# A change to a kernel

A Trainium2 kernel in raw Bass. Each change is traced through the code before it is run; then its result is given, and at the end why.

## The inputs

From the reference program:

~~~python
D_MODEL = 1024
BATCH = 1
SEQ = 512
DEPTH = 1
DEC_BATCH = 1
DEC_SEQ = 512
PAST_LEN = 128
GRID_W = 64
HEAD_DIM = 64
N_Q_HEADS = 8
N_KV_HEADS = 2
Q_GROUP = N_Q_HEADS // N_KV_HEADS
ATTN_W = N_Q_HEADS * HEAD_DIM
KV_W = N_KV_HEADS * HEAD_DIM
LRU_W = D_MODEL - ATTN_W
LRU_BLOCKS = 8
LRU_BLOCK_DIM = LRU_W // LRU_BLOCKS
CONV_W = 4
LRU_C = 8.0
N_EXPERTS = 16
EXPERT_CAPACITY_FACTOR = 2
D_EXPERT = D_MODEL
Q_BLOCK = 128
ROPE_THETA = 10000.0
EPS = 1e-6
IN_W = ATTN_W + 2 * KV_W + 2 * LRU_W
kernel_name = "hybrid_gqa_rglru_ec_moe_encoder"
_drawn_inputs = setup_inputs
def setup_inputs(seed: int = 0) -> dict:
    key = jax.random.key(seed)
    ks = jax.random.split(key, 20)
    f32 = jnp.float32
    nrm = lambda k, shape, s: jax.random.normal(k, shape, f32) * s
    u = jax.random.uniform(ks[12], (DEPTH, 2, LRU_W), f32, minval=0.9, maxval=0.999)
    a_base = u ** (1.0 / LRU_C)
    lam = jnp.log(a_base) - jnp.log1p(-a_base)
    return {
        "x_prompt": nrm(ks[0], (BATCH, SEQ, D_MODEL), 1.0),
        "x_sample": nrm(ks[1], (DEC_BATCH, DEC_SEQ, D_MODEL), 1.0),
        "norm1_g": 1.0 + nrm(ks[2], (DEPTH, D_MODEL), 0.02),
        "w_in": nrm(ks[3], (DEPTH, D_MODEL, IN_W), D_MODEL ** -0.5),
        "q_norm_g": 1.0 + nrm(ks[4], (DEPTH, HEAD_DIM), 0.02),
        "k_norm_g": 1.0 + nrm(ks[5], (DEPTH, HEAD_DIM), 0.02),
        "conv_w": nrm(ks[6], (DEPTH, CONV_W, LRU_W), CONV_W ** -0.5),
        "conv_b": nrm(ks[7], (DEPTH, LRU_W), 0.02),
        "lru_w_r": nrm(ks[8], (DEPTH, 2, LRU_BLOCKS, LRU_BLOCK_DIM, LRU_BLOCK_DIM), LRU_BLOCK_DIM ** -0.5),
        "lru_b_r": nrm(ks[9], (DEPTH, 2, LRU_W), 0.02),
        "lru_w_i": nrm(ks[10], (DEPTH, 2, LRU_BLOCKS, LRU_BLOCK_DIM, LRU_BLOCK_DIM), LRU_BLOCK_DIM ** -0.5),
        "lru_b_i": nrm(ks[11], (DEPTH, 2, LRU_W), 0.02),
        "lru_lambda": lam,
        "w_out": nrm(ks[13], (DEPTH, D_MODEL, D_MODEL), D_MODEL ** -0.5),
        "norm2_g": 1.0 + nrm(ks[14], (DEPTH, D_MODEL), 0.02),
        "router_w": nrm(ks[15], (DEPTH, D_MODEL, N_EXPERTS), D_MODEL ** -0.5),
        "exp_w_gate": nrm(ks[16], (DEPTH, N_EXPERTS, D_MODEL, D_EXPERT), D_MODEL ** -0.5),
        "exp_w_up": nrm(ks[17], (DEPTH, N_EXPERTS, D_MODEL, D_EXPERT), D_MODEL ** -0.5),
        "exp_w_down": nrm(ks[18], (DEPTH, N_EXPERTS, D_EXPERT, D_MODEL), D_EXPERT ** -0.5),
    }
def setup_inputs(seed=0):
    import zlib
    import numpy as np
    out = dict(_drawn_inputs(seed))
    spreads = {}
    factors = {'norm1_g': 3.412,
     'q_norm_g': 8.0,
     'k_norm_g': 8.0,
     'lru_b_r': 8.0,
     'lru_b_i': 7.82,
     'norm2_g': 3.828}
    for name, (base, spread) in spreads.items():
        noise = np.random.default_rng([zlib.crc32(name.encode()), seed]).standard_normal(out[name].shape)
        drawn = base * np.exp(spread * noise) if base else spread * noise
        out[name] = __import__('jax').numpy.asarray(drawn.astype(out[name].dtype))
    for name, factor in factors.items():
        out[name] = (out[name] * factor).astype(out[name].dtype)
    return out
~~~

## The kernel

This version passes the check below. Parts that the changes do not touch are left out, as marked.

~~~python
from contextlib import ExitStack
import concourse.bass as bass
from concourse import mybir
F32 = mybir.dt.float32
F32R = mybir.dt.float32r
U32 = mybir.dt.uint32
ALU = mybir.AluOpType
ACT = mybir.ActivationFunctionType
AX_X = mybir.AxisListType.X
P = 128
SEQS = 2
GRID_W = 64
ROPE_THETA = 10000.0
EPS = 1e-6
LRU_C = 8.0
CONV_LEFT = 2
def layer_program(nc, x0, x1, norm1_g, w_in, q_norm_g, k_norm_g, conv_w, conv_b, lru_w_r, lru_b_r,
                  lru_w_i, lru_b_i, lru_lambda, w_out, norm2_g, router_w, w_gate, w_up, w_down,
                  rope_cos, rope_sin, y):
    S, D = x0.shape[1], x0.shape[2]
    T = SEQS * S
    NB = T // P
    BPS = S // P
    KC = D // P
    HD = q_norm_g.shape[1]
    LRU_W = lru_lambda.shape[2]
    CT = LRU_W // P
    ATTN_W = D - LRU_W
    HQ = ATTN_W // HD
# ... lines 30 to 34 left out
    E = router_w.shape[2]
    CAP = 2 * S // E
    assert SEQS * CAP == P and HD * 2 == P
    h2_rows = nc.dram_tensor("h2_rows", (T, D), F32, kind="Internal").ap()
    GW = 256
    XR0, GATE0 = QKV, QKV + LRU_W
    GROUPS = [("xr", 0, XR0), ("xr", 2, XR0 + GW), ("qkv", 2 * GW, 2 * GW), ("qkv", 0, 0), ("qkv", GW, GW),
# ... lines 42 to 46 left out
    sem = lambda name: ctx.enter_context(nc.semaphore(name))
    base = -(-nc.sbuf_base // 64) * 64
    K = 1024
    def at(name, offset, shape, dt):
# ... lines 51 to 58 stand in the diff
    root1 = small[:, 16:24]
# ... lines 60 to 66 stand in the diff
    hT_hi = at("hT_hi", R1, [P, KC, T], F32R)
    hT_lo = at("hT_lo", R1 + 32 * K, [P, KC, T], F32R)
    w_raw = at("w_raw", R1 + 64 * K, [P, KC, GW], F32)
    w_hi = at("w_hi", R1 + 72 * K, [P, 2, KC, GW], F32R)
    w_lo = at("w_lo", R1 + 88 * K, [P, 2, KC, GW], F32R)
    XP = S + TAPS - 1
# ... lines 73 to 82 left out
    mult = [at(f"mult{d}", R3 + (16 + 16 * d) * K, [P, T], F32) for d in range(2)]
# ... lines 84 to 97 left out
    NH = HQ + KVH
# ... lines 99 to 114 left out
    pairs = [R6 + 12 * K + 6 * K * i for i in range(BPS)] + [R1 + 120 * K + 512]
    q_pair = [at(f"q_pair{i}", o, [P, HQ, 2, HD], F32) for i, o in enumerate(pairs)]
    k_pair = [at(f"k_pair{i}", o + 4 * K, [P, KVH, 2, 2, HD], F32) for i, o in enumerate(pairs)]
# ... lines 118 to 130 stand in the diff
        R1 + 64 * K + 8 * K * k for k in range(2)]
    wo_hi = [at(f"wo_hi{k}", o, [P, D], F32R) for k, o in enumerate(wo_at)]
    wo_lo = [at(f"wo_lo{k}", o + 4 * K, [P, D], F32R) for k, o in enumerate(wo_at)]
    wo_raw = [at(f"wo_raw{k}", o + 4 * K, [P, D], F32) for k, o in enumerate(wo_at)]
# ... lines 135 to 144 stand in the diff
    RAW0 -= RAW0 % 64
    raw_gate = at("raw_gate", RAW0, [P, 4, 2, D], F32)
    raw_down = at("raw_down", R1 + 64 * K, [P, 4, 2, D], F32)
    raw_up = at("raw_up", R1 + 96 * K, [P, 4, 2, D], F32)
    SPLIT = 6
    e_hi = at("e_hi", R1 + 8 * K, [P, SPLIT, D], F32R)
    e_lo = at("e_lo", R1 + 32 * K, [P, SPLIT, D], F32R)
    xs = at("xs", R1 + 56 * K, [P, 2, D], F32)
    xsT_hi = at("xsT_hi", SM, [P, 2, KC, P], F32R)
    xsT_lo = at("xsT_lo", SM + 8 * K, [P, 2, KC, P], F32R)
    silu = at("silu", SM + 16 * K, [P, D], F32)
    hid = at("hid", SM + 20 * K, [P, D], F32)
    hidT_hi = at("hidT_hi", SM + 24 * K, [P, KC, P], F32R)
# ... lines 158 to 164 stand in the diff
    g1_loaded, vec_loaded = sem("g1_loaded"), sem("vec_loaded")
    pool_ready, ident_zeroed = sem("pool_ready"), sem("ident_zeroed")
# ... lines 167 to 171 left out
    vec_t, vec_copied = sem("vec_t"), sem("vec_copied")
# ... lines 173 to 185 left out
    scores_done, max_done, exp_done, recip_done, prob_done = (
        sem("scores_done"), sem("max_done"), sem("exp_done"), sem("recip_done"), sem("prob_done"))
    probT_done, probT_hi_done, probT_lo_done = sem("probT_done"), sem("probT_hi_done"), sem("probT_lo_done")
    pv_done, mixA_hi_done, mixA_lo_done = sem("pv_done"), sem("mixA_hi_done"), sem("mixA_lo_done")
    consts3_loaded, mixL_hi_done, mixL_lo_done = sem("consts3_loaded"), sem("mixL_hi_done"), sem("mixL_lo_done")
    wo_loaded = [sem(f"wo_loaded{k}") for k in range(KC)]
    wo_hi_done, wo_lo_done = sem("wo_hi_done"), sem("wo_lo_done")
    xa_loaded = sem("xa_loaded")
    outproj_done, x2_done, sumsq2_done, root2_done, h2_done = (
# ... lines 195 to 204 stand in the diff
    row_hi, row_lo, row_used = sem("row_hi"), sem("row_lo"), sem("row_used")
    idx_copied, xs_loaded, xsT_done, xsT_hi_done, xsT_lo_done = (
        sem("idx_copied"), [sem(f"xs_loaded{i}") for i in range(2)], sem("xsT_done"), sem("xsT_hi_done"), sem("xsT_lo_done"))
# ... lines 208 to 214 left out
        before = sum(GROUPS[i][0] == kind for i in range(g))
# ... lines 216 to 226 left out
    LRU_AT = {}
# ... lines 228 to 256 left out
        first = [step for step in LRU_AT.get(n, []) if step[0] == "scan"]
# ... lines 258 to 266 left out
    HEADS = SEQS * HQ
    UNITS = HEADS * BPS
# ... lines 269 to 274 left out
        first = 3 + 7 * i
# ... lines 276 to 280 left out
    WO_EARLY = 6
# ... lines 282 to 301 left out
    def pair_cols(head):
        kv = head % HQ // (HQ // KVH)
        first = 2 * HD * kv + (HD if head % 2 == 0 else 0)
        return slice(first, first + 2 * HD)
    def v_of(v):
# ... lines 307 to 318 stand in the diff
                    for n in range(P // BD):
                        sp.dma_start(bd_raw[n * BD:(n + 1) * BD, 2 * d + m, n * BD:(n + 1) * BD],
# ... lines 321 to 359 left out
        sp.dma_start(g2b[:, :], norm2_g[0:1, :].to_broadcast([P, D])).then_inc(consts3_loaded, 16)
        sp.dma_start(router[:, :, :], router_w[0].rearrange("(k p) e -> p k e", p=P)).then_inc(consts3_loaded, 16)
        sp.wait_ge(pv_done, UNITS)
        def load(raw, i, w, e, loaded):
            sp.dma_start(raw[:, i, :, :], w[0, e, 2 * i * P:2 * (i + 1) * P, :].rearrange("(r p) n -> p r n", p=P)
                         if isinstance(e, int) else
# ... lines 366 to 372 stand in the diff
                    load(raw_gate, i, w_gate, 0, gate_loaded)
            if b:
                c = b - 1
# ... lines 376 to 394 stand in the diff
        def step_loads(e, first=False):
            for i in range(4):
                if first and i == 2:
                    for p in range(2):
                        sp.wait_ge(xs_loaded[p], 16)
# ... lines 400 to 414 left out
    def _(pool):
# ... lines 416 to 462 left out
        for kind, n in attn:
            if kind == "split_lo" and n >= 2 * WO_EARLY:
                i, cols = (n - 2 * WO_EARLY) // 2, slice(n % 2 * S, (n % 2 + 1) * S)
                pool.wait_ge(mixL_hi_done, n - 2 * WO_EARLY + 1)
                pool.tensor_tensor(mixL_lo[:, i, cols], lru_out[:, i, cols], mixL_hi[:, i, cols].bitcast(F32), ALU.subtract).then_inc(mixL_lo_done, 1)
            elif kind == "slot" and 0 <= n - 1 < UNITS:
                u = n - 1
# ... lines 470 to 482 stand in the diff
        for e in range(4):
# ... lines 484 to 493 stand in the diff
            pool.wait_ge(ys_done, e + 2)
            pool.sem_inc(scatter_ready, 1)
            pool.indirect_dma_start(y, bass.IndirectOffsetOnAxis(ap=idx_now[:, 2:3], axis=0), ys[:, :], None, compute_op=ALU.add).then_inc(scattered, 16)
            pool.wait_ge(scattered, e * 16 + 16)
            pool.sem_inc(ys_free, 1)
        pool.sem_inc(ys_free, 1)
        with pool.Fori(0, (E - 4) // 2) as pair:
            e = pair * 2
# ... lines 502 to 514 stand in the diff
            if kind == "square":
                if n == 0:
# ... lines 517 to 520 left out
                act.activation(qk_sq[:, n % 2, :], qkv[:, n, 0:QK], ACT.Square).then_inc(qk_sq_done, 1)
# ... lines 522 to 524 left out
            elif kind == "hi":
# ... lines 526 to 530 left out
                for copy in range(2):
                    ins = act.activation(k_pair[i][:, :, 0, copy, :].bitcast(F32R),
# ... lines 533 to 616 left out
        for kind, n in attn:
# ... lines 618 to 636 left out
            elif kind == "slot":
# ... lines 638 to 649 left out
                if u < UNITS:
                    if u == 0:
                        act.wait_ge(gated, SEQS * CT)
                    act.wait_ge(max_done, u + 1)
                    if u >= PROB_SLOTS:
                        act.wait_ge(probT_done, BPS * ((u - PROB_SLOTS) // BPS + 1))
                    act.activation(prob[:, u % PROB_SLOTS, :], bank[:, u % 2, :], ACT.Exp, bias=row_stat[:, 0, u:u + 1],
                                   accum_out=row_stat[:, 1, u:u + 1]).then_inc(exp_done, 1)
# ... lines 658 to 684 stand in the diff
            if isinstance(row, int) and 16 <= row < 19:
                act.wait_ge(row_used, row - 11)
            elif not isinstance(row, int) or row >= SPLIT:
                act.wait_ge(row_used, first + back if back >= 0 else first - -back)
            act.activation(e_hi[:, (8 * m + j) % SPLIT, :], raw[:, j // 2, j % 2, :], ACT.Copy).then_inc(row_hi, inc)
        def turn_hi(out, done, count, out_done):
# ... lines 691 to 696 left out
        def results(e):
            act.wait_ge(ys_free, e + 1)
            act.activation(ys[:, :], bank[:, 4:6, :].rearrange("p a b -> p (a b)"), ACT.Copy,
                           scale=gate_all[:, e:e + 1] if isinstance(e, int) else gate_all[:, bass.ds(e, 1)]).then_inc(ys_done, 1)
        def step_hi(e, parity):
# ... lines 702 to 705 left out
            for j in range(8):
                hi_row(n, 1, raw_down, down_loaded, (e + 1) * 16, j)
                if j == 5:
                    act.wait_ge(hid_done, e + 1)
# ... lines 710 to 718 stand in the diff
        turn_hi(xsT_hi[:, 1, :, :], xsT_done, 2, xsT_hi_done)
        for j in range(8):
# ... lines 721 to 745 left out
    def _(pe):
# ... lines 747 to 751 left out
        for step in steps:
            kind, arg = step[0], step[1:]
            if kind == "normalise":
# ... lines 755 to 760 left out
                for h in range(2):
                    for k in range(4):
                        ins = pe.transpose(bank[:, 4 + 2 * (b % 2) + h, k * P:(k + 1) * P],
# ... lines 764 to 771 stand in the diff
                what, c0, _ = GROUPS[g]
                if g == 0 and j % 2 == 0:
# ... lines 774 to 779 left out
                if what == "qkv":
                    for i in range(2):
                        tok = slice((2 * j + i) * P, (2 * j + i + 1) * P)
                        for k in range(KC):
                            ins = product(bank[:, j, i * GW:(i + 1) * GW], hT_hi[:, k, tok], hT_lo[:, k, tok],
                                          wh[:, k, :], wl[:, k, :], k == 0, k == KC - 1)
                else:
                    ch = slice((j % 2) * P, (j % 2 + 1) * P)
                    tok = slice((j // 2) * S, (j // 2 + 1) * S)
                    for k in range(KC):
                        ins = product(bank[:, j, :], wh[:, k, ch], wl[:, k, ch], hT_hi[:, k, tok], hT_lo[:, k, tok],
                                      k == 0, k == KC - 1)
                ins.then_inc(proj_done, 1)
            elif kind == "gates":
# ... lines 794 to 798 left out
                for m in range(2):
                    for s in range(SEQS):
                        tok = slice(s * S, (s + 1) * S)
                        ins = product(bank[:, 4 + 2 * m + s, :], bd_hi[:, 2 * d + m, :], bd_lo[:, 2 * d + m, :],
                                      xc_hi[:, tok], xc_lo[ct][:, tok], True, True)
                ins.then_inc(gates_done, 1)
        def transposes(out_bank, pieces, done):
# ... lines 806 to 812 stand in the diff
                if k < ATTN_W // P:
                    pe.wait_ge(mixA_lo_done, k + 1)
# ... lines 815 to 821 stand in the diff
            return ins
        for kind, n in attn:
# ... lines 824 to 836 left out
            elif kind == "slot":
# ... lines 838 to 854 left out
                if 0 <= v < UNITS:
                    head, kc = divmod(v, BPS)
                    pair, s = head // 2, head // HQ
                    if kc == 0 and head % 2 == 0 and pair:
                        pe.wait_ge(mixA_lo_done, pair if pair < PAIRS_ONE_BANK else pair - 1)
                    pe.wait_ge(v_lo_done, 1)
                    pe.wait_ge(v_zeroed, 2)
                    pe.wait_ge(probT_lo_done, v + 1)
# ... lines 863 to 905 stand in the diff
                    cols = slice(h * 512, (h + 1) * 512)
                    ins = product(bank[:, first_bank + h, :], l_hi[:, j, :], l_lo[:, j, :], e_hi[:, slot, cols], e_lo[:, slot, cols],
                                  j == 0, j == 7)
                ins.then_inc(row_used, inc_last if j == 7 else 1)
        def turn_tokens(loaded, parity):
            pe.wait_ge(xs_loaded[parity], loaded)
            for h in range(2):
                transposes(6 + h, [xs[:, parity, (4 * h + i) * P:(4 * h + i + 1) * P] for i in range(4)], xsT_done)
        def turn_hidden(e):
            pe.wait_ge(hid_done, e + 1)
            for h in range(2):
# ... lines 917 to 923 stand in the diff
        rows(0, 2, 2, xsT_hi[:, 0, :, :], xsT_lo[:, 0, :, :], {})
        def step_pe(e, parity, more):
            n = (e + 1) * 24
            other = 1 - parity
            def hidden():
                pe.wait_ge(xsT_lo_done, e * 2 + 4)
# ... lines 930 to 951 left out
    def _(dve):
        own = [0]
        def link(ins):
            own[0] += 1
            ins.then_inc(dve_step, 1)
            dve.wait_ge(dve_step, own[0])
# ... lines 958 to 1006 left out
        for step in steps:
            kind, arg = step[0], step[1:]
            if kind == "normalise":
# ... lines 1010 to 1019 left out
                if b < NB:
# ... lines 1021 to 1025 left out
                    dve.scalar_tensor_tensor(out=x_norm[:, b % 2, :], in0=x_nat[:, b, :], scalar=rstd1[:, b:b + 1],
                                             in1=g1b[:, :], op0=ALU.mult, op1=ALU.mult).then_inc(xn_ready, 1)
                if b and b != BPS:
                    empty_turned(b - 1)
            elif kind == "w_lo":
                g, = arg
                dve.wait_ge(whi_done, g + 1)
                dve.tensor_tensor(w_lo[:, g % 2, :, :], w_raw[:, :, :], w_hi[:, g % 2, :, :].bitcast(F32),
# ... lines 1034 to 1040 stand in the diff
                link(dve.tensor_scalar(sp_neg, lam, -1.0, None, ALU.mult))
                dve.tensor_tensor(sp_abs, lam, sp_neg, ALU.max).then_inc(sp_abs_done, 1)
                dve.tensor_scalar(sp_pos, sp_neg, 0.0, None, ALU.max)
                dve.wait_ge(sp_exp_done, 1)
                link(dve.tensor_scalar(sp_den, sp_exp, 2.0, None, ALU.add))
# ... lines 1046 to 1106 left out
        for kind, n in attn:
# ... lines 1108 to 1115 left out
            elif kind == "slot":
# ... lines 1117 to 1126 left out
                if 0 <= u - 1 < UNITS:
                    dve.wait_ge(exp_done, u)
                    dve.reciprocal(row_stat[:, 2, u - 1:u], row_stat[:, 1, u - 1:u]).then_inc(recip_done, 1)
                if 0 <= t < UNITS:
                    dve.wait_ge(probT_hi_done, t + 1)
                    dve.tensor_tensor(probT_lo[:, t % BPS, :], bank[:, 2 + t % BPS, :], probT_hi[:, t % BPS, :].bitcast(F32),
                                      ALU.subtract).then_inc(probT_lo_done, 1)
# ... lines 1134 to 1187 stand in the diff
            dve.tensor_tensor(e_lo[:, slot, :], raw[:, j // 2, j % 2, :], e_hi[:, slot, :].bitcast(F32), ALU.subtract).then_inc(row_lo, inc)
        def turn_lo(out, hi, hi_done, count, done):
            for h in range(2):
                dve.wait_ge(hi_done, count + (h + 1))
                dve.tensor_tensor(out[:, 4 * h:4 * h + 4, :], bank[:, 6 + h, :].rearrange("p (k t) -> p k t", k=4),
                                  hi[:, 4 * h:4 * h + 4, :].bitcast(F32), ALU.subtract).then_inc(done, 1)
# ... lines 1194 to 1247 left out
    S, D = inputs["x_prompt"].shape[1:]
# ... lines 1249 to 1257 left out
~~~

## The check

Each version is built for the chip and then run in the instruction-level simulator with its race detector on. The run must end, and the outputs must be finite and agree with the reference within bounds. A version can fail by a data race, a semaphore race, a deadlock, NaN or inf, wrong values, a read of memory that it has not written, or a refusal by the build. The simulator fills memory that was never written with NaN and refuses most reads of bytes that still belong to an earlier tile.

## Change 1, to the kernel above

~~~diff
--- before.py
+++ after.py
@@ -51,8 +51,9 @@
         return nc.alloc_sbuf_tensor_at(name, shape, dt, offset=base + offset)
     ident = at("ident", 0, [P, P], F32)
     small = at("small", 512, [P, 256], F32)
-    vec_rows = at("vec_rows", 1536, [44, P], F32)
-    vecs = at("vecs", 2048, [P, 44], F32)
+    VECS = 44 + D // P
+    vec_rows = at("vec_rows", 1536, [VECS, P], F32)
+    vecs = at("vecs", 2048, [P, VECS], F32)
     SM = 2560
     eps = small[:, 0:1]
     sumsq1 = small[:, 8:16]
@@ -60,7 +61,7 @@
     rstd1 = small[:, 24:32]
     sp_neg, sp_abs, sp_exp, sp_den, sp_z, sp_z2, sp_p, sp_pos = (small[:, 32 + 8 * i:40 + 8 * i] for i in range(8))
     lru_c, neg_c, neg_2c = (small[:, 96 + 8 * i:104 + 8 * i] for i in range(3))
-    V_CONVW, V_CONVB, V_BR, V_BI, V_LAM = 0, 16, 20, 28, 36
+    V_CONVW, V_CONVB, V_BR, V_BI, V_LAM, V_G2 = 0, 16, 20, 28, 36, 44
     lru_out = at("lru_out", SM, [P, CT, T], F32)
     qkv = at("qkv", SM + 16 * K, [P, NB, QKV], F32)
     R1 = SM + 40 * K
@@ -118,13 +119,14 @@
     assert R6 + 36 * K + 768 <= nc.sbuf_usable_end - base
     assert QK * 4 == 2560 and VW * NB * 4 == 10 * K
     QUIET = R1 + 48 * K
-    h2T = at("h2T", QUIET, [P, 2, KC, P], F32)
+    x2T = at("x2T", QUIET, [P, 2, KC, P], F32)
     g2b = at("g2b", QUIET + 8 * K, [P, D], F32)
     router = at("router", QUIET + 12 * K, [P, KC, E], F32)
     R5 = QUIET + 12 * K + 512
     aff_e = at("aff_e", R5, [P, NB, E], F32)
-    aff_pad = at("aff_pad", R5 + 512, [P, BPS, 48], F32)
-    aff_stat = at("aff_stat", R5 + 512 + 768, [P, 3, NB], F32)
+    aff = at("aff", R5 + 512, [P, NB, E], F32)
+    aff_stat = at("aff_stat", R5 + 1024, [P, 4, NB], F32)
+    x2_stat = at("x2_stat", R5 + 1024 + 128, [P, 4, NB], F32)
     mixL_hi = at("mixL_hi", R1 + 32 * K, [P, CT, T], F32R)
     mixL_lo = at("mixL_lo", SM, [P, CT, T], F32R)
     wo_at = [SM + 16 * K + 8 * K * k for k in range(3)] + [R1 + 102 * K + 8 * K * k for k in range(3)] + [
@@ -135,10 +137,12 @@
     x_again = at("x_again", R1 + 80 * K, [P, D], F32)
     x2 = at("x2", R1 + 84 * K, [P, 2, D], F32)
     h2 = at("h2", R1 + 92 * K, [P, 2, D], F32)
-    aff_work = at("aff_work", R1, [48, 2, S], F32)
-    top_val = at("top_val", R1 + 4 * K, [48, CAP], F32)
-    top_idx = at("top_idx", R1 + 4 * K + 256, [48, CAP], U32)
-    stacked = at("stacked", R1 + 4 * K + 512, [E, 2, P], F32)
+    FINDS, QUADS = 2, 4
+    work = at("work", R1 + 128 * K, [P, FINDS, S], F32)
+    stacked = at("stacked", R1 + 132 * K, [E, 2, P], F32)
+    top_val = at("top_val", R1 + 133 * K, [P, FINDS * 8], F32)
+    top_idx = at("top_idx", R1 + 133 * K + 64, [P, FINDS * 8], U32)
+    first_row = small[:, 123:124]
     idx_all = at("idx_all", SM - 256, [P, E], U32)
     gate_all = at("gate_all", SM - 128, [P, E], F32)
     RAW0 = nc.sbuf_usable_end - base - 32 * K
@@ -158,7 +162,7 @@
     hidT_lo = at("hidT_lo", SM + 28 * K, [P, KC, P], F32R)
     ys = at("ys", SM + 32 * K, [P, D], F32)
     idx_now = at("idx_now", SM + 36 * K, [P, 4], U32)
-    assert RAW0 >= R1 + 128 * K
+    assert RAW0 >= R1 + 133 * K + 128
     assert R3 + 36 * K <= nc.sbuf_usable_end - base, (R3 + 36 * K, nc.sbuf_usable_end - base)
     bank = nc.alloc_psum_tensor("bank", [P, 8, 512], F32)
     x_loaded = [sem(f"x_loaded{b}") for b in range(NB)]
@@ -195,10 +199,13 @@
         sem("outproj_done"), sem("x2_done"), sem("sumsq2_done"), sem("root2_done"), sem("h2_done"))
     x2_stored = [sem(f"x2_stored{i}") for i in range(2)]
     h2_stored = [sem(f"h2_stored{i}") for i in range(2)]
-    h2T_done, h2T_out, logits_done = sem("h2T_done"), sem("h2T_out"), sem("logits_done")
-    aff_shifted, aff_exp_done, aff_done, affT_done = sem("aff_shifted"), sem("aff_exp_done"), sem("aff_done"), sem("affT_done")
-    stacked_done, stackedT_done, routed = sem("stacked_done"), sem("stackedT_done"), sem("routed")
-    pad_zeroed = sem("pad_zeroed")
+    x2T_done, x2T_out, logits_done, router_done = sem("x2T_done"), sem("x2T_out"), sem("logits_done"), sem("router_done")
+    root_bias_done = sem("root_bias_done")
+    aff_shifted, aff_exp_done, aff_done, affT_done, affT_out = (
+        sem("aff_shifted"), sem("aff_exp_done"), sem("aff_done"), sem("affT_done"), sem("affT_out"))
+    top_done, found, vals_stacked, idx_stacked = sem("top_done"), sem("found"), sem("vals_stacked"), sem("idx_stacked")
+    stackedT_done, routed = sem("stackedT_done"), sem("routed")
+    work_zeroed, first_done = sem("work_zeroed"), sem("first_done")
     gate_loaded = [sem(f"gate_loaded{i}") for i in range(4)]
     down_loaded = [sem(f"down_loaded{i}") for i in range(4)]
     up_loaded = [sem(f"up_loaded{i}") for i in range(4)]
@@ -307,12 +314,19 @@
         return v[:, :, HD:HD + 2 * HD * KVH].rearrange("p b (g w) -> p b g w", g=KVH)[:, :, :, 0:HD]
     def v_in(qkv):
         return qkv[:, :, QK:QKV].rearrange("p b (g w) -> p b g w", g=KVH)
+    def aff_bank(b):
+        return 4 if b == NB - 1 else 6
+    def stack(copy, s, find, what, top, done):
+        for q in range(QUADS):
+            slot = CAP * s + 32 * find + 8 * q
+            ins = copy(stacked[:, what, slot:slot + 8], top[32 * q:32 * q + E, 8 * find:8 * find + 8])
+        ins.then_inc(done, 1)
     block = ctx.enter_context(nc.Block())
     @block.sync
     def _(sp):
         rows = [(0, conv_w[0].rearrange("t (c p) -> (t c) p", p=P)), (16, conv_b[0].rearrange("(c p) -> c p", p=P)),
                 (20, lru_b_r[0].rearrange("d (c p) -> (d c) p", p=P)), (28, lru_b_i[0].rearrange("d (c p) -> (d c) p", p=P)),
-                (36, lru_lambda[0].rearrange("d (c p) -> (d c) p", p=P))]
+                (36, lru_lambda[0].rearrange("d (c p) -> (d c) p", p=P)), (44, norm2_g[0].rearrange("(c p) -> c p", p=P))]
         def load_bd(ct):
             for d in range(2):
                 for m, w in enumerate((lru_w_r, lru_w_i)):
@@ -366,7 +380,7 @@
                          w[0, bass.ds(e, 1), 2 * i * P:2 * (i + 1) * P, :].rearrange("o (r p) n -> p (o r) n", p=P)).then_inc(loaded[i], 16)
         for b in range(NB):
             if b:
-                sp.wait_ge(x2_done, b)
+                sp.wait_ge(x2_done, 2 * b)
             sp.dma_start(x_again[:, :], (x0 if b < BPS else x1)[0, (b % BPS) * P:(b % BPS + 1) * P, :]).then_inc(xa_loaded, 16)
             if b == 0:
                 for i in range(4):
@@ -376,19 +390,19 @@
                 sp.dma_start(y[c * P:(c + 1) * P, :], x2[:, c % 2, :]).then_inc(x2_stored[c % 2], 16)
                 sp.wait_ge(h2_done, c + 1)
                 sp.dma_start(h2_rows[c * P:(c + 1) * P, :], h2[:, c % 2, :]).then_inc(h2_stored[c % 2], 16)
-        sp.wait_ge(outproj_done, NB)
+        sp.wait_ge(outproj_done, 2 * NB)
         for i in range(1, 4):
             load(raw_up, i, w_up, 0, up_loaded)
         for i in range(2):
             load(raw_down, i, w_down, 0, down_loaded)
-        sp.wait_ge(x2_done, NB)
+        sp.wait_ge(x2_done, 2 * NB)
         sp.dma_start(y[(NB - 1) * P:NB * P, :], x2[:, (NB - 1) % 2, :]).then_inc(x2_stored[(NB - 1) % 2], 16)
         sp.wait_ge(h2_done, NB)
         sp.dma_start(h2_rows[(NB - 1) * P:NB * P, :], h2[:, (NB - 1) % 2, :]).then_inc(h2_stored[(NB - 1) % 2], 16)
         for i in range(2):
             sp.wait_ge(x2_stored[i], 16 * (NB // 2))
             sp.wait_ge(h2_stored[i], 16 * (NB // 2))
-        sp.wait_ge(h2T_done, 2 * NB)
+        sp.wait_ge(x2T_done, 2 * NB)
         load(raw_up, 0, w_up, 0, up_loaded)
         for i in range(2, 4):
             load(raw_down, i, w_down, 0, down_loaded)
@@ -470,13 +484,17 @@
                 pool.wait_ge(recip_done, u + 1)
                 pool.tensor_scalar(prob[:, u % PROB_SLOTS, :], prob[:, u % PROB_SLOTS, :], row_stat[:, 2, u:u + 1], 1.0,
                                    ALU.mult, ALU.mult).then_inc(prob_done, 1)
-        pool.wait_ge(scores_done, UNITS)
-        pool.memset(aff_pad[:, :, :], 0.0).then_inc(pad_zeroed, 1)
-        pool.wait_ge(outproj_done, NB)
+        pool.wait_ge(probT_done, UNITS)
+        pool.memset(work[:, :, :], 0.0).then_inc(work_zeroed, 1)
+        pool.memset(top_val[:, :], 0.0).then_inc(work_zeroed, 1)
+        pool.wait_ge(consts3_loaded, 2 * 16)
+        pool.tensor_tensor(router[:, :, :], router[:, :, :], vecs[:, V_G2:V_G2 + KC].unsqueeze(2).to_broadcast([P, KC, E]),
+                           ALU.mult).then_inc(router_done, 1)
+        pool.wait_ge(outproj_done, 2 * NB)
         for j in range(SPLIT):
             pool.wait_ge(row_hi, j + 1)
             pool.tensor_tensor(e_lo[:, j, :], raw_gate[:, j // 2, j % 2, :], e_hi[:, j, :].bitcast(F32), ALU.subtract).then_inc(row_lo, 1)
-        pool.wait_ge(routed, 2)
+        pool.wait_ge(routed, 1)
         for i in range(2):
             pool.wait_ge(h2_stored[i], 16 * (NB // 2))
             pool.wait_ge(x2_stored[i], 16 * (NB // 2))
@@ -484,10 +502,8 @@
             p = e % 2
             if e >= 2:
                 pool.wait_ge(xsT_done, 2 * (e - 1))
-            pool.tensor_copy(idx_now[:, p:p + 1], idx_all[:, e:e + 1]).then_inc(idx_copied, 1)
-            pool.wait_ge(idx_copied, e + 1)
             pool.sem_inc(gather_ready, 1)
-            pool.indirect_dma_start(xs[:, p, :], None, h2_rows, bass.IndirectOffsetOnAxis(ap=idx_now[:, p:p + 1], axis=0)).then_inc(xs_loaded[p], 16)
+            pool.indirect_dma_start(xs[:, p, :], None, h2_rows, bass.IndirectOffsetOnAxis(ap=idx_all[:, e:e + 1], axis=0)).then_inc(xs_loaded[p], 16)
         def scatter_step(e, copied):
             pool.tensor_copy(idx_now[:, 2:3], idx_all[:, bass.ds(e, 1)] if not isinstance(e, int) else idx_all[:, e:e + 1]).then_inc(idx_copied, 1)
             pool.wait_ge(idx_copied, copied)
@@ -502,13 +518,13 @@
             for parity in range(2):
                 pool.wait_ge(xsT_done, e * 2 + (2 * parity + 6))
                 pool.tensor_copy(idx_now[:, parity:parity + 1], idx_all[:, bass.ds(e + (parity + 4), 1)]).then_inc(idx_copied, 1)
-                pool.wait_ge(idx_copied, e * 2 + (5 + 2 * parity))
+                pool.wait_ge(idx_copied, e * 2 + (1 + 2 * parity))
                 pool.sem_inc(gather_ready, 1)
                 pool.indirect_dma_start(xs[:, parity, :], None, h2_rows,
                                         bass.IndirectOffsetOnAxis(ap=idx_now[:, parity:parity + 1], axis=0)).then_inc(xs_loaded[parity], 16)
-                scatter_step(e + parity, e * 2 + (6 + 2 * parity))
+                scatter_step(e + parity, e * 2 + (2 + 2 * parity))
         for e in range(E - 4, E):
-            scatter_step(e, 4 + 2 * (E - 4) + e - (E - 4) + 1)
+            scatter_step(e, 2 * (E - 4) + e - (E - 4) + 1)
     @block.scalar
     def _(act):
         def prepare(kind, n=0):
@@ -658,27 +674,50 @@
         for k in range(WO_EARLY, KC):
             for half in range(2):
                 split_wo_hi(k, half)
-        for b in range(NB + 1):
-            if b < NB:
-                act.wait_ge(x2_done, b + 1)
-                if b:
-                    act.wait_ge(h2_done, b)
-                if b >= 2:
-                    act.wait_ge(h2_stored[b % 2], 16 * (b // 2))
-                    act.wait_ge(h2T_done, 2 * (b - 1))
-                act.activation(h2[:, b % 2, :], x2[:, b % 2, :], ACT.Square, accum_out=sumsq1[:, b:b + 1]).then_inc(sumsq2_done, 1)
-                act.wait_ge(sumsq2_done, b + 1)
-                act.activation(root1[:, b:b + 1], sumsq1[:, b:b + 1], ACT.Sqrt, scale=1.0 / D, bias=eps).then_inc(root2_done, 1)
+        def half_stat(b, h):
+            act.wait_ge(x2_done, 2 * b + h + 1)
+            if b and h == 0:
+                act.wait_ge(h2_done, b)
+            if b >= 2:
+                act.wait_ge(h2_stored[b % 2], 16 * (b // 2))
+            cols = slice(h * 512, (h + 1) * 512)
+            act.activation(h2[:, b % 2, cols], x2[:, b % 2, cols], ACT.Square, accum_out=x2_stat[:, h, b:b + 1]).then_inc(sumsq2_done, 1)
+            act.wait_ge(x2T_done, 2 * b + h + 1)
+            if b >= 2:
+                act.wait_ge(logits_done, b - 1)
+            act.activation(x2T[:, b % 2, 4 * h:4 * h + 4, :], bank[:, 4 + h, :].rearrange("p (k t) -> p k t", k=4),
+                           ACT.Copy).then_inc(x2T_out, 1)
+        def root(b):
+            act.wait_ge(root_bias_done, b + 1)
+            act.wait_ge(sumsq2_done, 2 * b + 2)
+            act.activation(root1[:, b:b + 1], x2_stat[:, 1, b:b + 1], ACT.Sqrt, scale=1.0 / D, bias=x2_stat[:, 2, b:b + 1]).then_inc(root2_done, 1)
+            act.activation(small[:, 122:123], eps, ACT.Exp)
+        def soft_exp(b):
+            act.wait_ge(aff_shifted, b + 1)
+            act.wait_ge(logits_done, b + 1)
+            act.activation(aff_e[:, b, :], bank[:, 7, b * E:(b + 1) * E], ACT.Exp, scale=rstd1[:, b:b + 1], bias=aff_stat[:, 1, b:b + 1],
+                           accum_out=aff_stat[:, 2, b:b + 1]).then_inc(aff_exp_done, 1)
+            if b < NB - 1:
+                act.activation(small[:, 122:123], eps, ACT.Sqrt)
+        def stack_vals(s, find):
+            act.wait_ge(top_done, CAP // 8 * s + QUADS * (find + 1))
+            copy = lambda out, top: act.activation(out, top, ACT.Copy)
+            stack(copy, s, find, 1, top_val, vals_stacked)
+            if find == 0:
+                act.wait_ge(found, FINDS * s + 1)
+                stack(copy, s, find, 0, top_idx, idx_stacked)
+        act.activation(small[:, 122:123], eps, ACT.Sqrt)
+        for b in range(NB):
+            half_stat(b, 0)
             if b:
-                c = b - 1
-                for h in range(2):
-                    act.wait_ge(h2T_done, 2 * c + h + 1)
-                    if c >= 2:
-                        act.wait_ge(logits_done, c - 1)
-                    act.activation(h2T[:, c % 2, 4 * h:4 * h + 4, :], bank[:, 4 + h, :].rearrange("p (k t) -> p k t", k=4),
-                                   ACT.Copy).then_inc(h2T_out, 1)
-        act.wait_ge(aff_shifted, 1)
-        act.activation(aff_e[:, :, :], aff_e[:, :, :], ACT.Exp).then_inc(aff_exp_done, 1)
+                soft_exp(b - 1)
+            if b == BPS + 2:
+                stack_vals(0, 0)
+            half_stat(b, 1)
+            root(b)
+            if b == BPS + 3:
+                stack_vals(0, 1)
+        soft_exp(NB - 1)
         def hi_row(first, m, raw, loaded, value, j, inc=1):
             row, back = first + (8 * m + j), 8 * m + j - (SPLIT - 1)
             act.wait_ge(loaded[j // 2], value)
@@ -710,9 +749,12 @@
                     silu_of(e + 1, n + 8)
             return n
         act.sem_inc(ys_done, 1)
-        act.wait_ge(outproj_done, NB)
+        act.wait_ge(outproj_done, 2 * NB)
         for j in range(SPLIT):
             hi_row(0, 0, raw_gate, gate_loaded, 16, j)
+            if j == 3:
+                stack_vals(1, 0)
+        stack_vals(1, 1)
         turn_hi(xsT_hi[:, 0, :, :], xsT_done, 0, xsT_hi_done)
         for j in range(SPLIT, 8):
             hi_row(0, 0, raw_gate, gate_loaded, 16, j, 9 if j == 7 else 1)
@@ -764,8 +806,8 @@
                                            x_norm[:, b % 2, (4 * h + k) * P:(4 * h + k + 1) * P], ident[:, :])
                     ins.then_inc(xt_done, 1)
             elif kind == "vectors":
-                pe.wait_ge(vec_loaded, 5 * 16)
-                pe.transpose(bank[:, 0, 0:44], vec_rows[:, :], ident[0:44, 0:44]).then_inc(vec_t, 1)
+                pe.wait_ge(vec_loaded, 6 * 16)
+                pe.transpose(bank[:, 0, 0:VECS], vec_rows[:, :], ident[0:VECS, 0:VECS]).then_inc(vec_t, 1)
                 pe.wait_ge(vec_copied, 1)
             elif kind == "project":
                 g, j = arg
@@ -806,7 +848,7 @@
             for i, piece in enumerate(pieces):
                 ins = pe.transpose(bank[:, out_bank, i * P:(i + 1) * P], piece, ident[:, :])
             ins.then_inc(done, 1)
-        def project_out(b, k):
+        def project_out(b, k, halves=(0, 1)):
             tok = slice(b * P, (b + 1) * P)
             if b == 0:
                 pe.wait_ge(wo_lo_done, 2 * (k + 1))
@@ -815,7 +857,7 @@
                 else:
                     pe.wait_ge(mixL_lo_done, 2 * (k - ATTN_W // P + 1))
             hi, lo, i = (mixA_hi, mixA_lo, k) if k < ATTN_W // P else (mixL_hi, mixL_lo, k - ATTN_W // P)
-            for h in range(2):
+            for h in halves:
                 cols = slice(h * 512, (h + 1) * 512)
                 ins = product(bank[:, 2 * (b % 2) + h, :], hi[:, i, tok], lo[:, i, tok], wo_hi[k][:, cols], wo_lo[k][:, cols],
                               k == 0, k == KC - 1)
@@ -863,43 +905,63 @@
                     blk, cols = BPS * s + kc, pair_cols(head)
                     product(bank[:, out_bank(pair), :], v_hi[:, blk, cols], v_lo[:, blk, cols], probT_hi[:, kc, :], probT_lo[:, kc, :],
                             head % 2 == 0 and kc == 0, head % 2 == 1 and kc == BPS - 1).then_inc(pv_done, 1)
-        for b in range(NB + 2):
-            if b < NB:
+        def turn_x2(b, h):
+            pe.wait_ge(x2_done, 2 * b + h + 1)
+            if b:
+                pe.wait_ge(x2T_out, 2 * (b - 1) + h + 1)
+            transposes(4 + h, [x2[:, b % 2, (4 * h + i) * P:(4 * h + i + 1) * P] for i in range(4)], x2T_done)
+        def logits_of(b, h):
+            pe.wait_ge(x2T_out, 2 * b + h + 1)
+            if b == 0 and h == 0:
+                pe.wait_ge(router_done, 1)
+            if b and h == 0:
+                pe.wait_ge(aff_exp_done, b)
+            for k in range(4 * h, 4 * h + 4):
+                ins = pe.matmul(bank[:, 7, b * E:(b + 1) * E], x2T[:, b % 2, k, :], router[:, k, :], start=(k == 0), stop=(k == KC - 1))
+            if h:
+                ins.then_inc(logits_done, 1)
+        def turn_aff(b):
+            pe.wait_ge(aff_done, b + 1)
+            if b == BPS:
+                pe.wait_ge(affT_out, 1)
+            pe.transpose(bank[0:E, aff_bank(b), (b % BPS) * P:(b % BPS + 1) * P], aff[:, b, :], ident[:, :]).then_inc(affT_done, 1)
+        for b in range(NB):
+            if b == 1:
+                pe.wait_ge(probT_lo_done, UNITS)
+                pe.wait_ge(mixA_lo_done, HEADS // 2)
+            ks = list(range(0 if b else WO_EARLY, KC))
+            middle = len(ks) // 2
+            for h in range(2):
                 if b >= 2:
-                    pe.wait_ge(x2_done, b - 1)
-                if b == 1:
-                    pe.wait_ge(probT_lo_done, UNITS)
-                    pe.wait_ge(mixA_lo_done, HEADS // 2)
-                for k in range(0 if b else WO_EARLY, KC):
-                    ins = project_out(b, k)
+                    pe.wait_ge(x2_done, 2 * (b - 2) + h + 1)
+                for k in ks[:middle]:
+                    project_out(b, k, (h,))
+                if h == 0 and b:
+                    turn_x2(b - 1, 1)
+                if h == 1:
+                    turn_x2(b, 0)
+                    if b:
+                        turn_aff(b - 1)
+                for k in ks[middle:]:
+                    ins = project_out(b, k, (h,))
                 ins.then_inc(outproj_done, 1)
-            c = b - 2
-            if 0 <= c < NB:
-                pe.wait_ge(h2T_out, 2 * (c + 1))
-                if c == 0:
-                    pe.wait_ge(consts3_loaded, 2 * 16)
-                for k in range(KC):
-                    ins = pe.matmul(bank[:, 7, c * E:(c + 1) * E], h2T[:, c % 2, k, :], router[:, k, :], start=(k == 0), stop=(k == KC - 1))
-                ins.then_inc(logits_done, 1)
-            c = b - 1
-            if 0 <= c < NB:
-                pe.wait_ge(h2_done, c + 1)
-                for h in range(2):
-                    if c:
-                        pe.wait_ge(h2T_out, 2 * (c - 1) + h + 1)
-                    transposes(4 + h, [h2[:, c % 2, (4 * h + i) * P:(4 * h + i + 1) * P] for i in range(4)], h2T_done)
-        pe.wait_ge(aff_done, 1)
-        for b in range(BPS):
-            ins = pe.transpose(bank[0:48, 6, b * P:(b + 1) * P], aff_pad[:, b, :], ident[:, :])
-        ins.then_inc(affT_done, 1)
-        pe.wait_ge(stacked_done, 1)
+                if h == 0 and b:
+                    logits_of(b - 1, 0)
+                    logits_of(b - 1, 1)
+        logits_of(NB - 1, 0)
+        turn_x2(NB - 1, 1)
+        logits_of(NB - 1, 1)
+        turn_aff(NB - 1)
+        pe.wait_ge(vals_stacked, FINDS * SEQS)
+        pe.wait_ge(idx_stacked, FINDS * SEQS)
         for i in range(2):
-            ins = pe.transpose(bank[:, 5, i * E:(i + 1) * E], stacked[:, i, :], ident[0:E, 0:E])
-        ins.then_inc(stackedT_done, 1)
+            pe.transpose(bank[:, 5 + i, 0:E], stacked[:, i, :], ident[0:E, 0:E]).then_inc(stackedT_done, 1)
         def rows(first, m, first_bank, l_hi, l_lo, between, inc_last=1):
             for j in range(8):
                 if j in between:
                     between[j]()
+                if isinstance(first, int) and first == 0 and m == 0 and j == 4:
+                    pe.wait_ge(xsT_lo_done, 2)
                 pe.wait_ge(row_lo, first + (8 * m + j + 1))
                 slot = (8 * m + j) % SPLIT
                 for h in range(2):
@@ -917,7 +979,7 @@
                 transposes(6 + h, [hid[:, (4 * h + i) * P:(4 * h + i + 1) * P] for i in range(4)], hidT_done)
         pe.wait_ge(routed, 2)
         turn_tokens(16, 0)
-        pe.wait_ge(xsT_lo_done, 2)
+        pe.wait_ge(xsT_lo_done, 1)
         def tokens_1():
             turn_tokens(16, 1)
         rows(0, 0, 0, xsT_hi[:, 0, :, :], xsT_lo[:, 0, :, :], {6: tokens_1}, 9)
@@ -1034,7 +1096,7 @@
                                   ALU.subtract).then_inc(wlo_done, 1)
             elif kind == "vectors":
                 dve.wait_ge(vec_t, 1)
-                dve.tensor_copy(vecs[:, :], bank[:, 0, 0:44]).then_inc(vec_copied, 1)
+                dve.tensor_copy(vecs[:, :], bank[:, 0, 0:VECS]).then_inc(vec_copied, 1)
                 dve.wait_ge(vec_copied, 1)
             elif kind == "softplus":
                 lam = vecs[:, V_LAM:V_LAM + 2 * CT]
@@ -1134,54 +1196,104 @@
         for k in range(WO_EARLY, KC):
             for half in range(2):
                 split_wo_lo(k, half)
-        for b in range(NB):
-            dve.wait_ge(outproj_done, b + 1)
+        def x2_half(b, h):
+            dve.wait_ge(outproj_done, 2 * b + h + 1)
             dve.wait_ge(xa_loaded, 16 * (b + 1))
             if b >= 2:
                 dve.wait_ge(x2_stored[b % 2], 16 * (b // 2))
-            dve.tensor_tensor(x2[:, b % 2, :], bank[:, 2 * (b % 2):2 * (b % 2) + 2, :].rearrange("p a b -> p (a b)"),
-                              x_again[:, :], ALU.add).then_inc(x2_done, 1)
-            dve.wait_ge(sumsq2_done, b + 1)
-            r, v, t = rstd1[:, b:b + 1], small[:, 120:121], small[:, 121:122]
-            link(dve.tensor_scalar(v, sumsq1[:, b:b + 1], 1.0 / D, EPS, ALU.mult, ALU.add))
+                dve.wait_ge(x2T_done, 2 * (b - 2) + h + 1)
+                dve.wait_ge(h2_done, b - 1)
+            cols = slice(h * 512, (h + 1) * 512)
+            dve.tensor_tensor(x2[:, b % 2, cols], bank[:, 2 * (b % 2) + h, :], x_again[:, cols], ALU.add).then_inc(x2_done, 1)
+        def root_bias(b):
+            dve.wait_ge(sumsq2_done, 2 * b + 1)
+            dve.tensor_scalar(x2_stat[:, 2, b:b + 1], x2_stat[:, 0, b:b + 1], 1.0 / D, EPS, ALU.mult, ALU.add).then_inc(root_bias_done, 1)
+        def rstd2(b):
+            r, v, t = rstd1[:, b:b + 1], x2_stat[:, 3, b:b + 1], small[:, 121:122]
+            dve.wait_ge(sumsq2_done, 2 * b + 2)
+            dve.wait_ge(root_bias_done, b + 1)
+            link(dve.scalar_tensor_tensor(out=v, in0=x2_stat[:, 1, b:b + 1], scalar=1.0 / D, in1=x2_stat[:, 2, b:b + 1],
+                                          op0=ALU.mult, op1=ALU.add))
             dve.wait_ge(root2_done, b + 1)
             link(dve.reciprocal(r, root1[:, b:b + 1]))
             link(newton(r, v, t))
-            if b == 0:
+        def h2_half(b, h):
+            if b == 0 and h == 0:
                 dve.wait_ge(consts3_loaded, 2 * 16)
-            dve.scalar_tensor_tensor(out=h2[:, b % 2, :], in0=x2[:, b % 2, :], scalar=r, in1=g2b[:, :],
-                                     op0=ALU.mult, op1=ALU.mult).then_inc(h2_done, 1)
-        logits = bank[:, 7, 0:NB * E].rearrange("p (b e) -> p b e", b=NB)
-        spread = lambda v: v.unsqueeze(2).to_broadcast([P, NB, E])
-        dve.wait_ge(logits_done, NB)
-        link(dve.tensor_reduce(aff_stat[:, 0, :], logits, AX_X, ALU.max))
-        dve.tensor_tensor(aff_e[:, :, :], logits, spread(aff_stat[:, 0, :]), ALU.subtract).then_inc(aff_shifted, 1)
-        dve.wait_ge(aff_exp_done, 1)
-        link(dve.tensor_reduce(aff_stat[:, 1, :], aff_e[:, :, :], AX_X, ALU.add))
-        link(dve.reciprocal(aff_stat[:, 2, :], aff_stat[:, 1, :]))
-        dve.wait_ge(pad_zeroed, 1)
-        for s in range(SEQS):
-            blocks = slice(s * BPS, (s + 1) * BPS)
-            ins = dve.tensor_tensor(aff_pad[:, :, 32 * s:32 * s + E], aff_e[:, blocks, :],
-                                    spread(aff_stat[:, 2, :])[:, blocks, :], ALU.mult)
-        ins.then_inc(aff_done, 1)
-        dve.wait_ge(affT_done, 1)
-        dve.wait_ge(outproj_done, NB)
-        link(dve.tensor_copy(aff_work[:, 0, :], bank[0:48, 6, :]))
+            dve.wait_ge(sumsq2_done, 2 * b + 2)
+            cols = slice(h * 512, (h + 1) * 512)
+            ins = dve.scalar_tensor_tensor(out=h2[:, b % 2, cols], in0=x2[:, b % 2, cols], scalar=rstd1[:, b:b + 1], in1=g2b[:, cols],
+                                           op0=ALU.mult, op1=ALU.mult)
+            if h:
+                ins.then_inc(h2_done, 1)
+        def soft_shift(b):
+            dve.wait_ge(logits_done, b + 1)
+            link(dve.tensor_reduce(aff_stat[:, 0, b:b + 1], bank[:, 7, b * E:(b + 1) * E], AX_X, ALU.max, negate=True))
+            dve.tensor_tensor(aff_stat[:, 1, b:b + 1], aff_stat[:, 0, b:b + 1], rstd1[:, b:b + 1], ALU.mult).then_inc(aff_shifted, 1)
+        def soft_share(b):
+            dve.wait_ge(aff_exp_done, b + 1)
+            link(dve.reciprocal(aff_stat[:, 3, b:b + 1], aff_stat[:, 2, b:b + 1]))
+            dve.tensor_scalar(aff[:, b, :], aff_e[:, b, :], aff_stat[:, 3, b:b + 1], None, ALU.mult).then_inc(aff_done, 1)
+        dve.memset(first_row[0:P // 2, :], 0.0).then_inc(first_done, 1)
+        dve.memset(first_row[P // 2:P, :], float(S)).then_inc(first_done, 1)
+        def affinities(first, last):
+            s = first // BPS
+            dve.wait_ge(affT_done, last)
+            if first == 0:
+                dve.wait_ge(work_zeroed, 2)
+            if first == BPS:
+                dve.wait_ge(found, FINDS)
+            cols = slice((first - BPS * s) * P, (last - BPS * s) * P)
+            dve.tensor_copy(work[0:E, 0, cols], bank[0:E, aff_bank(first), cols]).then_inc(affT_out, 1)
+            dve.wait_ge(affT_out, 1 + s + (first == NB - 1))
+        def top_round(s, r):
+            def now(r):
+                return slice(32 * (r % QUADS), 32 * (r % QUADS) + E), r // QUADS
+            rows, f = now(r)
+            eight = slice(8 * f, 8 * f + 8)
+            if s:
+                dve.wait_ge(vals_stacked, FINDS * s)
+                dve.wait_ge(idx_stacked, FINDS * s)
+            dve.max(top_val[rows, eight], work[rows, f, :]).then_inc(top_done, 1)
+            dve.wait_ge(top_done, CAP // 8 * s + r + 1)
+            if r < CAP // 8 - 1:
+                rows_next, f_next = now(r + 1)
+                link(dve.match_replace(work[rows_next, f_next, :], top_val[rows, eight], work[rows, f, :], -1.0))
+            if r % QUADS == QUADS - 1:
+                used = 32 * (QUADS - 1) + E
+                dve.max_index(top_idx[0:used, eight], top_val[0:used, eight], work[0:used, f, :]).then_inc(found, 1)
+                if f:
+                    dve.wait_ge(found, FINDS * s + f + 1)
+                    stack(dve.tensor_copy, s, f, 0, top_idx, idx_stacked)
+        for b in range(NB):
+            x2_half(b, 0)
+            root_bias(b)
+            if b:
+                soft_shift(b - 1)
+                soft_share(b - 1)
+            x2_half(b, 1)
+            rstd2(b)
+            if b == NB - 1:
+                soft_shift(b)
+            h2_half(b, 0)
+            if b == NB - 1:
+                soft_share(b)
+            h2_half(b, 1)
+            if b == BPS:
+                affinities(0, BPS)
+            if b >= BPS and b < NB - 1:
+                for r in range(3 * (b - BPS), min(3 * (b - BPS) + 3, CAP // 8)):
+                    top_round(0, r)
+            if b == NB - 1:
+                affinities(BPS, NB - 1)
+        affinities(NB - 1, NB)
         for r in range(CAP // 8):
-            now, then = aff_work[:, r % 2, :], aff_work[:, (r + 1) % 2, :]
-            eight = slice(8 * r, 8 * r + 8)
-            link(dve.max(top_val[:, eight], now))
-            link(dve.max_index(top_idx[:, eight], top_val[:, eight], now))
-            if r < CAP // 8 - 1:
-                link(dve.match_replace(then, top_val[:, eight], now, -1.0))
-        link(dve.tensor_copy(stacked[:, 0, 0:CAP], top_idx[0:E, :]))
-        dve.tensor_scalar(stacked[:, 0, CAP:P], top_idx[32:32 + E, :], float(S), None, ALU.add)
-        dve.tensor_copy(stacked[:, 1, 0:CAP], top_val[0:E, :])
-        dve.tensor_copy(stacked[:, 1, CAP:P], top_val[32:32 + E, :]).then_inc(stacked_done, 1)
+            top_round(1, r)
         dve.wait_ge(stackedT_done, 1)
-        dve.tensor_copy(idx_all[:, :], bank[:, 5, 0:E]).then_inc(routed, 1)
-        dve.tensor_copy(gate_all[:, :], bank[:, 5, E:2 * E]).then_inc(routed, 1)
+        dve.wait_ge(first_done, 2)
+        dve.tensor_scalar(idx_all[:, :], bank[:, 5, 0:E], first_row, None, ALU.add).then_inc(routed, 1)
+        dve.wait_ge(stackedT_done, 2)
+        dve.tensor_copy(gate_all[:, :], bank[:, 6, 0:E]).then_inc(routed, 1)
         def lo_row(first, m, raw, j, inc=1):
             slot = (8 * m + j) % SPLIT
             dve.wait_ge(row_hi, first + (8 * m + j + 1))
~~~

### Trace

1. Hunks in order.
- Layout: `vecs`/`vec_rows` grow from 44 to 52; `V_G2` = 44; `x2T` replaces `h2T`; `aff`, `aff_stat`, `x2_stat`; `work`, `stacked`, `top_val`, `top_idx` move to R1+128K..133K+128; `first_row` = small column 123; RAW0 assert.
- Semaphores are renamed and split; helpers `aff_bank`, `stack`; a sixth vector DMA.
- SP: `x2_done` and `outproj_done` count halves.
- Pool: memsets of `work` and `top_val`, router scaled by norm2_g, gathers straight from `idx_all`, `idx_copied` renumbered.
- Act: `half_stat`, `root`, `soft_exp`, `stack_vals`.
- PE: halved projections, `turn_x2`, `logits_of`, `turn_aff`, transposes to banks 5 and 6, earlier start on `xsT_lo_done`.
- DVE: halves, per-block softmax, top-k over four partition quadrants, `first_row` add.

2. Space. `vecs` ends at 2048+208 = 2256, below `idx_all` at 2304. `aff_stat` and `x2_stat` end at R5+1280, inside the old R5+1376. For the assert: R1 = 42.5K, so R1+133K+128 = 179840 B; plus the 32 KiB raw buffer gives 212608 B from `base`. The Trainium skill's SBUF page gives about 208 KiB usable (212992), leaving 384 B for `base` and rounding. `nc.sbuf_base` is not printed, so this stays a small risk.

3. norm2_g. Rows 44..51 are `(c p) -> c p`; after the transpose `vecs[p, 44+c]` is channel 128c+p. The router is `(k p) e -> p k e`, so the multiply pairs equal channels. `vec_loaded` becomes 6*16; the issuing loop is left out. PE waits `router_done` before the first logits. Logits are x2·(g·router), with the row scale restored in `scale=rstd1[:, b:b + 1]` and bias −max·rstd. The softmax is algebraically the old one.

4. Projection at b=0. `ks` = [6, 7], middle 1. h=0: both, `outproj_done` 1. h=1: k=6, then `turn_x2(0, 0)` into bank 4 before the b==1 waits. Is bank 4 still probT (2+t%4)? The last PV product waits `probT_lo_done, v + 1` = UNITS, so DVE has finished with it. Banks 6 and 7 are first used at b=1, behind `mixA_lo_done, HEADS // 2`. Closed.

5. Cycle check, middle trip b=5. PE h=0 waits `x2_done` 7, runs k=0..3, then `turn_x2(4, 1)` (`x2_done` 10, `x2T_out` 8), then k=4..7 and `outproj_done` 11. `logits_of(4, 0)` wants `aff_exp_done` 4, given by `soft_exp(3)` in Act's trip 4. `logits_of(4, 1)` wants `x2T_out` 10: Act's `half_stat(4, 1)` needed `x2T_done` 10, just issued. Act then does `root(4)`, DVE finishes `rstd2(4)` and h2, `h2_done` 5, which admits `half_stat(5, 0)`. DVE's `x2_half(5, 0)` needs `outproj_done` 11, and feeds `turn_x2(5, 0)`. `turn_aff(4)` needs `aff_done` 5, from `soft_share(4)` before `x2_half(5, 1)`, after Act's `soft_exp(4)`. Nothing waits on itself.

6. `turn_aff(4)` also wants `affT_out` 1. DVE's trip 4 ends with `affinities(0, 4)`, wanting `affT_done` 4: `turn_aff(3)` in PE's trip 4. Before it, DVE's `rstd2(4)` needs PE's trip 5 h=0, which precedes `turn_aff(4)`. Closes.

7. Last trip. PE: `turn_aff(6)`, `logits_of(7, 0)` with `aff_exp_done` 7, `turn_x2(7, 1)`, `logits_of(7, 1)`, `turn_aff(7)`. DVE after `x2_half(7, 1)`: `rstd2(7)` needs `root(7)`, which needs `x2T_done` 16; then `soft_shift(7)`, `h2_half`, `soft_share(7)`. Act between `root(7)` and `soft_exp(7)` runs `stack_vals(0, 1)`, wanting `top_done` 8. Rounds 0-2, 3-5, 6-7 ran in DVE trips 4, 5, 6, so it is met. `stack_vals(0, 0)` at b=6 wants 4 and `found` 1, met in trip 5.

8. PSUM. Could PE meet a reader in bank 7? DVE's max precedes `aff_shifted`, Act's Exp follows it, and PE's next group waits `aff_exp_done`. Bank 6: PE writes blocks 4..6 after `affT_out` 1; block 7 goes to bank 4, after `x2T_out` 15 was awaited in `logits_of(7, 0)`, so DVE can read bank 6 meanwhile. Final transposes sit in banks 5 and 6, each read after its own `stackedT_done` count. `turn_tokens` waits `routed` 2 before reusing bank 6. The four `start` matmul groups per bank never interleave accumulation. No collision.

9. Top-k. Round r uses quadrant r%4 and plane r//4; `match_replace` writes the next quadrant from this one, with both inputs on one start partition, and the result is linked. After r=3, plane 0 quadrant q still holds the state before round q, so one `max_index` over 112 rows finds all four. Rows between were zeroed by Pool (`work_zeroed` 2). Could `max_index` be overrun? The copy of sequence 1 waits `found` 2; sequence 1 rounds wait `vals_stacked` 2 and `idx_stacked` 2.

10. `idx_stacked` is raised by two engines. Act gives one per sequence (find 0), DVE one (find 1): 2, then 4. DVE's wait for 2 cannot be met by sequence 1, because neither producer can reach it before that wait. PE waits 4. Slots 64s+32f+8q fill all 128 columns. After transposing, partitions 64..127 receive +512 from `first_row`, set under `first_done` 2. Unsigned to fp32 and back is exact below 1024.

11. Buffer reuse. `e_lo` (R1+32K..56K) covers `x2T` at 48K..56K. Pool waits `row_hi`, issued by Act after `soft_exp(7)`, which waited `logits_done` 8. `xs` (56K..64K) covers g2b, router and the affinity tables; gathers wait `routed` and `h2_stored`, after all those reads. `x2` is rewritten after `x2_stored`, `x2T_done` and `h2_done`. `raw_up` ends at 128K, where `work` starts. Whether R1+128K..133K held only prob, freed by `probT_done, UNITS`, rests on layout lines left out, as does the last occupant of R1+48K..56K before `x2T`.

12. `idx_copied`: four copies per pair trip, e = 2·pair, so targets e*2+1, +2, +3, +4; the tail starts at 25 after 24. Correct. `idx_all` is never rewritten, so the first four gathers need no copy.

13. Early rows: `turn_lo` raises one per half; j=0..3 needs 1, j=4 waits 2, and `tokens_1` at j=6 reuses banks 6 and 7 after both halves were read. `gate_all` is written before `routed` 2, which precedes every expert product.

14. Weighing. No fault is found in printed lines. Left over are the 384 B margin, the unseen former tenants of `work`, and rounding of logits near the top-64 cut. The riskiest new access is the refill of `work` for sequence 1, closed by `dve.wait_ge(found, FINDS)`. A pass is forecast.

Verdict before the run: it passes the check (chance of passing: 77 in 100).

### Result

The version passed the check. It also gave the right result on a Trainium2 chip.

## Why change 1 passed

A near version failed with a data race:

~~~text
PsumBankConflict: PSUM bank conflict (core 0): DVE READ(bank) and the earlier PE WRITE(bank) both use PSUM bank 5, partitions 0-31, and nothing orders them: the earlier instruction is PE instruction #2315 and engine DVE is only synchronized with PE instructions through #2314.
Prior Instruction I-5282 :  PE Matmult out=[dt.float32@bank_set+2576:[[4096, 128], [1, 16]]] in=[dt.float32@ident_49_set:[[128, 16], [1, 16]], dt.float32@stacked_149_set+128:[[256, 16], [1, 128]]] start_tensor_calc=True stop_tensor_calc=True is_transpose=True tile_size=(32, 128) tile_position=(0, 0)  update:S[stackedT_done]++1
[cut]
~~~

From that version to this one:

~~~diff
--- before.py
+++ after.py
@@ -956,5 +956,5 @@
         pe.wait_ge(idx_stacked, FINDS * SEQS)
         for i in range(2):
-            pe.transpose(bank[:, 5, i * E:(i + 1) * E], stacked[:, i, :], ident[0:E, 0:E]).then_inc(stackedT_done, 1)
+            pe.transpose(bank[:, 5 + i, 0:E], stacked[:, i, :], ident[0:E, 0:E]).then_inc(stackedT_done, 1)
         def rows(first, m, first_bank, l_hi, l_lo, between, inc_last=1):
             for j in range(8):
@@ -1294,5 +1294,5 @@
         dve.tensor_scalar(idx_all[:, :], bank[:, 5, 0:E], first_row, None, ALU.add).then_inc(routed, 1)
         dve.wait_ge(stackedT_done, 2)
-        dve.tensor_copy(gate_all[:, :], bank[:, 5, E:2 * E]).then_inc(routed, 1)
+        dve.tensor_copy(gate_all[:, :], bank[:, 6, 0:E]).then_inc(routed, 1)
         def lo_row(first, m, raw, j, inc=1):
             slot = (8 * m + j) % SPLIT
~~~

The riskiest place is the routing hand-off. PE issues two transposes, each raising `stackedT_done`, and DVE reads the first result after `dve.wait_ge(stackedT_done, 1)`, while the second may still be writing. Splitting the banks keeps this safe: `pe.transpose(bank[:, 5 + i, 0:E], ...)` puts indices in bank 5 and gates in bank 6, and `gate_all` reads bank 6 only after `dve.wait_ge(stackedT_done, 2)`.

The near version wrote both into bank 5, the second at `i * E` = column 16. The message's output offset 2576 is 5 × 512 + 16, so PE #2315 is the second transpose, while DVE was synchronized only through #2314. The reader is likely the `idx_all` read behind the wait for 1; the message does not print the DVE instruction. Columns 0..15 and 16..31 are disjoint, yet the message counts by bank and partitions 0-31.

The deciding rule stands in the message and in the Trainium skill's PSUM page: a TensorE write and a VectorE read of one bank and quadrant must be ordered, even at different columns. The page says such a collision raises an error on the chip; the near version's chip behaviour is not run.

The kernel before the change also used bank 5 twice, but raised `stackedT_done` only on the last transpose, so its wait for 1 covered both.

The trace in hindsight. The forecast was right. Step 8 decided it: it placed the final transposes in banks 5 and 6, "each read after its own `stackedT_done` count". One of its phrases is false: "The four `start` matmul groups per bank" does not hold for bank 7, where `bank[:, 7, b * E:(b + 1) * E]` opens eight, one per block with NB = 8. They still run one after another. Step 6 also says that DVE's trip 4 ends with `affinities(0, 4)`, but top rounds 0 to 2 follow it in that trip; its ordering argument is not affected.

Step 14 ranked the refill of `work` as riskiest and did not single out the bank split. Steps 2 and 11 rested on left-out values: `nc.sbuf_base`, and the earlier tenants of `work` and of R1+48K..56K. The run settles these for this build: it fits, no race or stale read was reported, and the doubt about rounding near the top-64 cut did no harm here.

To carry over. When a change gives each of two PE writes its own semaphore count so that DVE can read the first early, check that the second write goes to another PSUM bank or quadrant, or is ordered after that read; disjoint columns of one bank and quadrant do not separate them.
